# A change to a kernel

A Trainium2 kernel in Tile. Each change is traced through the code before it is run; then its result is given, and at the end why.

## The inputs

From the reference program:

~~~python
D_MODEL = 1024
BATCH = 1
SEQ = 512
DEPTH = 1
N_MEM = 256
NSA_WIDTH = D_MODEL // 2
HG_WIDTH = D_MODEL - NSA_WIDTH
NSA_HEAD_DIM = 64
NSA_HEADS = NSA_WIDTH // NSA_HEAD_DIM
NSA_KV_GROUPS = 2
NSA_HPG = NSA_HEADS // NSA_KV_GROUPS
CMP_BLOCK = 32
CMP_STRIDE = 16
CMP_HIDDEN = 256
SEL_BLOCK = 64
SEL_TOP_N = 16
WINDOW = 512
Q_BLOCK = 128
FORCE_BONUS = 1.0e4
HG_KEY_DIM = 128
HG_VAL_DIM = 128
HG_HEADS = HG_WIDTH // HG_VAL_DIM
HG_CHUNK = 64
XA_HEADS = 4
XA_HEAD_DIM = D_MODEL // XA_HEADS
MOE_GROUPS = 4
MOE_EXPERTS_PER_GROUP = 8
MOE_N_EXPERTS = MOE_GROUPS * MOE_EXPERTS_PER_GROUP
MOE_TOP_K = 2
MOE_D_FF = 512
MOE_BLOCK = 128
DEEPNORM_ALPHA = (2.0 * DEPTH) ** 0.25
DEEPNORM_BETA = (8.0 * DEPTH) ** -0.25
LN_EPS = 1e-5
RMS_EPS = 1e-6
NEG_INF = -1e30
NSA_Q_COLS = NSA_HEADS * NSA_HEAD_DIM
NSA_KV_COLS = NSA_KV_GROUPS * NSA_HEAD_DIM
NSA_GATE_COLS = NSA_HEADS * 3
HG_QF_COLS = HG_HEADS * HG_KEY_DIM
HG_IV_COLS = HG_HEADS * HG_VAL_DIM
~~~

The reference program's inputs, by name, type and shape:

~~~text
x: float32 [1, 512, 1024]
mem: float32 [1, 256, 1024]
w_in: float32 [1, 1024, 3352]
cmp_pe_k: float32 [1, 32, 64]
cmp_pe_v: float32 [1, 32, 64]
cmp_w1_k: float32 [1, 2048, 256]
cmp_w2_k: float32 [1, 256, 64]
cmp_w1_v: float32 [1, 2048, 256]
cmp_w2_v: float32 [1, 256, 64]
nsa_norm_g: float32 [1, 512]
hg_lb_logits: float32 [2, 512]
hg_norm_g: float32 [1, 128]
w_out: float32 [1, 1024, 1024]
ln1_g: float32 [1, 1024]
ln1_b: float32 [1, 1024]
xa_wq: float32 [1, 1024, 1024]
xa_wk: float32 [1, 1024, 1024]
xa_wv: float32 [1, 1024, 1024]
xa_wo: float32 [1, 1024, 1024]
ln2_g: float32 [1, 1024]
ln2_b: float32 [1, 1024]
moe_w_group: float32 [1, 1024, 4]
moe_b_group: float32 [1, 4]
moe_w_expert: float32 [1, 1024, 32]
moe_b_expert: float32 [1, 32]
moe_w_gate: float32 [1, 32, 1024, 512]
moe_w_up: float32 [1, 32, 1024, 512]
moe_w_down: float32 [1, 32, 512, 1024]
ln3_g: float32 [1, 1024]
ln3_b: float32 [1, 1024]
~~~

## The kernel

This version passes the check below. Parts that the changes do not touch are left out, as marked.

~~~python
from contextlib import ExitStack
from itertools import zip_longest
import numpy as np
import concourse.bacc as bacc
import concourse.bass as bass
import concourse.tile as tile
from concourse import mybir
from concourse.bass_utils import run_bass_kernel_spmd
F32 = mybir.dt.float32
F32R = mybir.dt.float32r
BF16 = mybir.dt.bfloat16
I32 = mybir.dt.int32
U8 = mybir.dt.uint8
AF = mybir.ActivationFunctionType
OP = mybir.AluOpType
AX = mybir.AxisListType
P = 128
S = 512
D = 1024
NT = S // P
KD = D // P
NEG = -1e30
ALPHA = 2.0 ** 0.25
LN_EPS = 1e-5
RMS_EPS = 1e-6
NE = 32
FF = 512
RING_B, RING_C = 5, 5
NOWHERE = 65536.0
COUNT = "an expert has 512 tokens at most"
FITS = "a block starts below the number of token-expert pairs, 1024"
def body(ctx, tc, A, out):
    nc = tc.nc
    V, SC, PO, PE, SP = nc.vector, nc.scalar, nc.gpsimd, nc.tensor, nc.sync
    const = ctx.enter_context(tc.tile_pool(name="const", bufs=1))
    lnp = ctx.enter_context(tc.tile_pool(name="lnp", bufs=4))
    psum = ctx.enter_context(tc.tile_pool(name="psum", bufs=1, space=bass.MemoryType.PSUM))
    cA = ctx.enter_context(ExitStack())
    cna = cA.enter_context(tc.tile_pool(name="cna", bufs=1))
    soft = cA.enter_context(tc.tile_pool(name="soft", bufs=2))
    strm = cA.enter_context(tc.tile_pool(name="strm", bufs=3))
    one = cA.enter_context(tc.tile_pool(name="one", bufs=1))
    res = cA.enter_context(tc.tile_pool(name="res", bufs=1))
    cR = ctx.enter_context(ExitStack())
    two = cR.enter_context(tc.tile_pool(name="two", bufs=1, side="right"))
    def slot(tag, name, shape, dt=F32):
        pool = res if tag[0] == "x" else one if tag[0] == "r" else two
        return pool.tile([P] + list(shape), dt, name=name, tag=tag)
    BANKS = {"ps": 4, "pj": 2, "ph": 2}
    turn = [0]
    def bank(name, tag=None):
        if tag is None:
            tag = ("ps", "pj", "ps", "ph", "ps", "pj", "ps", "ph")[turn[0] % 8]
            turn[0] += 1
        return psum.tile([P, 512], F32, name=name, tag=tag, bufs=BANKS[tag])
    def f(ap):
        return ap.bitcast(F32)
    def mm(o, l, r, start, stop):
        PE.matmul(o, l, r, start=start, stop=stop, skip_group_check=True)
    def mm3(o, lh, ll, rh, rl, start, stop):
        mm(o, lh, rh, start, False)
        mm(o, lh, rl, False, False)
        mm(o, ll, rh, False, stop)
    def parts(hi, lo, src, scale=None):
        if scale is None:
            SC.copy(hi, src)
            V.tensor_tensor(lo, src, f(hi), OP.subtract)
        else:
            SC.activation(hi, src, AF.Copy, scale=scale)
            V.scalar_tensor_tensor(lo, src, scale, f(hi), op0=OP.mult, op1=OP.subtract)
    SC.preload_act_table_set("natural_log_exp_and_others")
    xn = [slot(f"r{a}", f"xn{a}", [2, D]) for a in range(2)]
    for i in range(NT):
        (SP if i % 2 == 0 else SC).dma_start(xn[i // 2][:, i % 2, :], A["x"][0, i * P:(i + 1) * P, :])
    jmp = soft.tile([P, P], F32, name="jmp", tag="Pt")
    PO.iota(jmp, pattern=[[1, P]], base=0, channel_multiplier=-1, allow_small_or_imprecise_dtypes=True)
    ident = const.tile([P, P], F32, name="ident")
    V.tensor_scalar(ident, jmp, 0.0, None, op0=OP.is_equal)
    identb = cna.tile([P, P], BF16, name="identb")
    V.tensor_scalar(identb, jmp, 0.0, None, op0=OP.is_equal)
    maskb = cna.tile([P, P], BF16, name="maskb")
    V.tensor_scalar(maskb, jmp, 0.0, NEG, op0=OP.is_gt, op1=OP.mult)
    before = const.tile([P, P], BF16, name="before")
    V.tensor_scalar(before, jmp, 0.0, None, op0=OP.is_gt)
    onesb = const.tile([P, P], BF16, name="onesb")
    PO.memset(onesb, 1.0)
    ones = cna.tile([P, P], F32, name="ones")
    PO.memset(ones, 1.0)
    epsr = const.tile([P, 2], F32, name="epsr")
    PO.memset(epsr[:, 0:1], RMS_EPS)
    PO.memset(epsr[:, 1:2], LN_EPS)
    sm = soft.tile([48, P], F32, name="sm", tag="Pt")
    PO.memset(sm, 0.0)
    SP.dma_start(sm[0:8, :], A["hg_lb_logits"].rearrange("r (h k) -> (r h) k", k=P))
    SP.dma_start(sm[8:12, :], A["nsa_norm_g"].rearrange("o (c p) -> (o c) p", p=P))
    SP.dma_start(sm[12:13, :], A["hg_norm_g"])
    SP.dma_start(sm[16:32, :], A["cmp_pe_k"][0].rearrange("(j r) d -> j (r d)", r=2))
    SP.dma_start(sm[32:48, :], A["cmp_pe_v"][0].rearrange("(j r) d -> j (r d)", r=2))
    win = A["w_in"][0]
    def stream(todo, look=2, place={}, rows=(0, 1), in_order=0, on_dve=0):
        halves = [(n, a) for n in range(len(todo)) for a in range(2)]
        raws = {}
        for n in range(len(halves) + look):
            if n < len(halves):
                t, a = halves[n]
                w = sum(s.shape[1] for s in todo[t])
                raw = cna.tile([P, 4, w], F32, name="raw", tag="raw", bufs=3)
                c = 0
                for s in todo[t]:
                    SP.dma_start(raw[:, :, c:c + s.shape[1]], s[rows[a] * 512:(rows[a] + 1) * 512, :].rearrange("(k p) c -> p k c", p=P))
                    c += s.shape[1]
                raws[n] = raw
            if n >= look:
                raw = raws.pop(n - look)
                if n - look in place:
                    hl = slot(place[n - look], "hl", [2, 4, raw.shape[2]], F32R)
                else:
                    hl = strm.tile([P, 2, 4, raw.shape[2]], F32R, name="hl", tag="hl", bufs=3)
                cp = SC.copy(hl[:, 0], raw)
                if n - look < in_order:
                    tc.keep_in_program_order(cp)
                (V if n - look < on_dve else PO).tensor_tensor(hl[:, 1], raw, f(hl[:, 0]), OP.subtract)
                yield hl
    def proj_parts(ws, rhs, outs):
        for a in range(2):
            w = next(ws)
            for c, o in enumerate(outs):
                cs = slice(c * P, (c + 1) * P)
                for k in range(4):
                    n = 4 * a + k
                    mm3(o, w[:, 0, k, cs], w[:, 1, k, cs], rhs(0, n), rhs(1, n), n == 0, n == KD - 1)
                yield
    def proj_T(ws, rhs, outs):
        for _ in proj_parts(ws, rhs, outs):
            pass
    def proj_N(ws, lhs, outs, ends=None):
        for a in range(2):
            w = next(ws)
            for i, o in enumerate(outs):
                for k in range(4):
                    n = 4 * a + k
                    mm3(o, lhs(0, n, i), lhs(1, n, i), w[:, 0, k, :], w[:, 1, k, :], n == 0 and i % 2 == 0, n == KD - 1)
                if a == 1 and ends:
                    ends(i)
    def halves_of_banks(name, n, tag=None):
        bs = [bank(name, tag) for _ in range(n // 2)]
        return bs, [bs[i // 2][:, (i % 2) * 256:(i % 2) * 256 + 256] for i in range(n)]
    def cols(c, n):
        return win[:, c:c + n]
    c0 = 1304
    CF, CQ, CI, CG = c0 + 512, c0, c0 + 1024, c0 + 1536
    todo = [[cols(512, 256)], [cols(768, 128), cols(1024, 128)], [cols(0, 256)], [cols(256, 256)],
            [cols(896, 128), cols(1152, 128)], [cols(1280, 128)],
            [cols(CF, 256)], [cols(CF + 256, 256)], [cols(CQ, 256)], [cols(CQ + 256, 256)],
            [cols(CI, 256)], [cols(CI + 256, 256)], [cols(CG, 256)], [cols(CG + 256, 256)]]
    ws = stream(todo, in_order=2, on_dve=1)
    xT = [[slot(f"t{2 * r + a}", f"xT{r}{a}", [4, S], F32R) for a in range(2)] for r in range(2)]
    for i in range(NT):
        for a in range(2):
            ps = bank("pst")
            for k in range(4):
                PE.transpose(ps[:, k * P:(k + 1) * P], xn[i // 2][:, i % 2, (4 * a + k) * P:(4 * a + k + 1) * P], ident)
            ts = slice(i * P, (i + 1) * P)
            parts(xT[0][a][:, :, ts], xT[1][a][:, :, ts], ps.rearrange("p (k t) -> p k t", t=P))
    def x_rhs(r, n):
        return xT[r][n // 4][:, n % 4, :]
    def x_lhs(r, n, i):
        return xT[r][n // 4][:, n % 4, i * P:(i + 1) * P]
    CT = slot("r3", "CT", [2, 2, S])
    pk = [bank("psc") for _ in range(2)]
    proj_T(ws, x_rhs, pk)
    for s in range(2):
        for g in range(2):
            a = slice(g * 64, g * 64 + 64)
            SC.copy(CT[0:64, s, g, :], pk[s][a, :])
            V.tensor_copy(CT[64:128, s, g, 0:S - 1], pk[s][a, 1:S])
    KK = [slot(f"k{s}", f"KK{s}", [2, 2, S], F32R) for s in range(2)]
    pk = [bank("psk") for _ in range(2)]
    proj_T(ws, x_rhs, pk)
    for s in range(2):
        for g in range(2):
            a = slice(g * 64, g * 64 + 64)
            for r in range(2):
                b = slice(r * 64, r * 64 + 64)
                parts(KK[s][b, g, 0, :], KK[s][b, g, 1, :], pk[s][a, :])
    ps = bank("pssm")
    PE.transpose(ps[:, 0:48], sm, ident[:48, :48])
    smT = cna.tile([P, 48], F32, name="smT")
# ... lines 189 to 191 left out
    lbt = cna.tile([P, 4, 4], F32, name="lbt")
    l0, l1 = smT[:, 0:4], smT[:, 4:8]
    V.tensor_tensor(lbt[:, 0, :], l0, l1, OP.max)
    V.tensor_tensor(lbt[:, 1, :], l0, lbt[:, 0, :], OP.subtract)
    V.tensor_tensor(lbt[:, 2, :], l1, lbt[:, 0, :], OP.subtract)
    SC.activation(lbt[:, 1:3, :], lbt[:, 1:3, :], AF.Exp)
    V.tensor_tensor(lbt[:, 3, :], lbt[:, 1, :], lbt[:, 2, :], OP.add)
    V.reciprocal(lbt[:, 3, :], lbt[:, 3, :])
    lb = cna.tile([P, 2, 4], F32, name="lb")
    V.tensor_tensor(lb[:, 0, :], lbt[:, 1, :], lbt[:, 3, :], OP.mult)
    V.tensor_scalar(lb[:, 1, :], lb[:, 0, :], -1.0, 1.0, op0=OP.mult, op1=OP.add)
    lm = cna.tile([P, 8, P], U8, name="lm")
    xor = soft.tile([P, 2, P], I32, name="xor", tag="PT", bufs=3)
# ... lines 205 to 207 left out
    xf = soft.tile([P, 2, P], F32, name="xf", tag="PT", bufs=3)
# ... lines 209 to 215 left out
    QS = [slot(f"q{a}", f"QS{a}", [4, S], F32R) for a in range(2)]
    for pc in range(2):
        pq = [bank("psq") for _ in range(2)]
        proj_T(ws, x_rhs, pq)
        for cc in range(2):
            for r in range(2):
                a, b = slice(r * 64, r * 64 + 64), slice(64 - r * 64, 128 - r * 64)
                parts(QS[pc][a, 2 * cc + r, :], QS[pc][b, 2 * cc + r, :], pq[cc][a, :], 0.125)
    w1 = []
    for jq, tg in enumerate(("r0", "r1", "r2", "x1")):
        w1.append(slot(tg, f"w1{jq}", [2, 4, 256]))
        for s, nm in enumerate(("k", "v")):
            tc.keep_in_program_order(SP.dma_start(
                w1[jq][:, s], A[f"cmp_w1_{nm}"][0, jq * 512:(jq + 1) * 512, :].rearrange("(j p) c -> p j c", p=P)))
    VN = slot("r5", "VN", [2, NT * 256])
    CMs = VN[:, 1].rearrange("p (a c) -> p a c", a=2)
    VN = VN[:, 0].rearrange("p (i c) -> p i c", c=256)
    bs, os_ = halves_of_banks("psv", NT)
    proj_N(ws, x_lhs, os_)
    for n in range(2):
        SC.copy(VN[:, 2 * n:2 * n + 2, :], bs[n].rearrange("p (i c) -> p i c", c=256))
    pg = bank("psg")
    proj_T(ws, x_rhs, [pg])
    gT = soft.tile([24, S], F32, name="gT", tag="Pt")
    SC.copy(gT, pg[0:24, :])
    ps = bank("psg2")
    for i in range(NT):
        PE.transpose(ps[:, i * 24:(i + 1) * 24], gT[:, i * P:(i + 1) * P], ident[:24, :24])
    G = cna.tile([P, NT, 24], F32, name="G")
    V.tensor_scalar(G, ps[:, 0:96].rearrange("p (i c) -> p i c", c=24), -80.0, None, op0=OP.max)
    SC.activation(G, G, AF.Exp, scale=-1.0)
    V.tensor_scalar(G, G, 1.0, None, op0=OP.add)
    V.reciprocal(G, G)
# ... lines 249 to 251 left out
    for s in range(2):
        for g in range(2):
            win_v = CT[:, s, g, :].rearrange("p (a b) -> p a b", b=16)
            for jh in range(2):
                src = win_v[:, jh:jh + 31, 0:16:2].rearrange("p i j -> p j i")
                pe_b = peT[s][:, 8 * jh:8 * jh + 8].unsqueeze(2).to_broadcast([P, 8, 31])
                V.tensor_tensor(Bt[s][:, 8 * jh:8 * jh + 8, 32 * g:32 * g + 31], src, pe_b, OP.add)
    psc = bank("pscmp", "ph")
    spare = slot("x0", "cmp", [2048])
    w2 = []
    for s, nm in enumerate(("k", "v")):
# ... lines 263 to 271 left out
    hid = soft.tile([P, 2, 256], F32, name="hid", tag="PT", bufs=3)
# ... lines 273 to 275 left out
    V.tensor_scalar(hu, hu, 0.044715, 1.0, op0=OP.mult, op1=OP.add)
    V.tensor_tensor(hu, hu, hid, OP.mult)
    V.tensor_scalar(hu, hu, -20.0, None, op0=OP.max)
    SC.activation(hu, hu, AF.Exp, scale=-2.0 * float(np.sqrt(2.0 / np.pi)))
    V.tensor_scalar(hu, hu, 1.0, None, op0=OP.add)
    V.reciprocal(hu, hu)
    V.tensor_tensor(hid, hid, hu, OP.mult)
    ps = bank("pshT", "ph")
# ... lines 284 to 290 left out
    ps = bank("pskc", "ph")
    for c in range(2):
        mm(ps[:, 0:64], w2[0][:, c, :], hT[:, c, 0:64], c == 0, c == 1)
    KC = slot("r2", "KC", [2, 8, P], F32R)
# ... lines 295 to 299 left out
    VC = cna.tile([P, 2, 2, P], F32, name="VC")
    PO.memset(VC, 0.0)
    for g in range(2):
        ps = bank("psvc", "ph")
# ... lines 304 to 310 left out
    V.tensor_scalar(cval, cval, 0.0, None, op0=OP.is_ge)
    V.memset(cval[:, :, 31:32], 0.0)
    V.tensor_scalar(cneg, cval, -1.0, -NEG, op0=OP.add, op1=OP.mult)
    CC = slot("r3", "CC", [2, 2, S])
    ScT, PcT = CC[:, 0], CC[:, 1]
    for g in range(2):
        ps = bank("psct", "ph")
# ... lines 318 to 321 left out
    for i in range(NT):
        ps = bank("psc2", "ph")
# ... lines 324 to 326 left out
        st = soft.tile([P, 3, 8], F32, name="sct")
# ... lines 328 to 338 left out
        ps = bank("psc3", "ph")
# ... lines 340 to 344 left out
    ON = slot("x1", "ON", [4, S])
    def nsa_pair(hp, fill=None):
        g = hp // 2
        oT = bank("oT", "ps")
        PTs = {}
        for b in range(2):
            for r in range(2):
                h = 2 * hp + r
                Pt = soft.tile([P, 1280], F32, name="Pt")
                st = soft.tile([P, 3, 4], F32, name="st")
                for i in range(NT):
                    n = (i + 1) * P
                    nn = max(n, 256)
                    ps = bank("pss", "ps")
                    q_ = QS[g][:, h % 4, i * P:(i + 1) * P]
                    mm(ps[:, 0:nn], q_, KK[b][:, g, 0, 0:nn], True, False)
                    mm(ps[:, 0:nn], q_, KK[b][:, g, 1, 0:nn], False, False)
                    mm(ps[:, n - P:n], identb, maskb, False, True)
                    V.tensor_reduce(st[:, 0, i:i + 1], ps[:, 0:n], AX.X, OP.max, negate=True)
                    SC.activation(Pt[:, offp[i]:offp[i] + n], ps[:, 0:n], AF.Exp, bias=st[:, 0, i:i + 1],
                                  accum_out=st[:, 1, i:i + 1])
                if fill:
                    next(fill)
                V.reciprocal(st[:, 2, :], st[:, 1, :])
                V.tensor_tensor(st[:, 2, :], st[:, 2, :], G[:, :, 3 * h + 1 + b], OP.mult)
                for i in range(NT):
                    n = (i + 1) * P
                    V.tensor_scalar(Pt[:, offp[i]:offp[i] + n], Pt[:, offp[i]:offp[i] + n], st[:, 2, i:i + 1], None,
                                    op0=OP.mult)
                PT = soft.tile([P, 1280], F32, name="PT", bufs=3)
                for js in ((0,), (1, 3), (2,)):
                    ps = bank("pspt", "ps")
                    c = 0
                    for j in js:
                        for i in range(j, NT):
                            t = PE.transpose(ps[:, c:c + P], Pt[:, offp[i] + j * P:offp[i] + (j + 1) * P], ident)
                            if fill and i == 0:
                                tc.keep_in_program_order(t)
                            c += P
                    o0 = offt[js[0]]
                    (V.tensor_copy if js[0] == 1 else SC.copy)(PT[:, o0:o0 + c], ps[:, 0:c])
                PTs[r] = PT
                yield
            for j in range(NT):
                for r in range(2):
                    n = (NT - j) * P
                    mm(oT[r * 64:(r + 1) * 64, j * P:S], VN[:, j, b * P + g * 64:b * P + g * 64 + 64],
                       PTs[r][:, offt[j]:offt[j] + n], b == 0 and j == 0, False)
        mm(oT, VC[:, g, hp % 2, :], PcT[:, g, :], False, True)
        SC.copy(ON[:, hp, :], oT)
    Q0 = slot("x0", "Q0", [4, S])
    F_ = slot("r0", "F", [4, S])
    K_ = slot("r1", "K", [4, S])
    def hgrn_f():
        for c in range(2):
            pf = [bank("psf", "pj") for _ in range(2)]
            proj_T(ws, x_rhs, pf)
            hs = slice(2 * c, 2 * c + 2)
            for n in range(2):
                V.tensor_scalar(K_[:, 2 * c + n, :], pf[n], -43.0, None, op0=OP.max)
            SC.activation(K_[:, hs], K_[:, hs], AF.Exp, scale=-1.0)
            SC.activation(K_[:, hs], K_[:, hs], AF.Ln, bias=1.0)
            SC.activation(K_[:, hs], K_[:, hs], AF.Exp, scale=-1.0)
            for n in range(2):
                h = 2 * c + n
                V.tensor_scalar(K_[:, h], K_[:, h], 1.0, lb[:, 1, h:h + 1], op0=OP.min, op1=OP.mult)
                V.tensor_scalar(F_[:, h], K_[:, h], lb[:, 0, h:h + 1], None, op0=OP.add)
                V.tensor_scalar(K_[:, h], K_[:, h], lb[:, 1, h:h + 1], -1.0, op0=OP.subtract, op1=OP.mult)
    def hgrn_q():
        for c in range(2):
            pf = [bank("psq", "pj") for _ in range(2)]
            proj_T(ws, x_rhs, pf)
            for n in range(2):
                SC.copy(Q0[:, 2 * c + n], pf[n])
    HI = slot("r4", "HI", [NT, 512])
    def hgrn_i():
        for c in range(2):
            bs, os_ = halves_of_banks("psi", NT, "pj")
            proj_N(ws, x_lhs, os_)
            for n in range(2):
                SC.copy(HI[:, 2 * n:2 * n + 2, c * 256:(c + 1) * 256], bs[n].rearrange("p (i c) -> p i c", c=256))
    KL = K_
    OH = Q0
    def hgrn_head(h):
        ATT = cna.tile([P, 1280], F32, name="ATT", bufs=2)
        AD = ATT[:, 0:S].rearrange("p (a t) -> p a t", t=P)
        PO.memset(AD, 0.0)
        def level_out(n, lhs, rhs):
            ps = bank("psl", "ph")
            for a in range(4):
                ts = slice(a * P, (a + 1) * P)
                mm(ps[:, ts], lhs[:, ts], rhs[:, ts], a == 0, a == 3)
            V.copy_predicated(AD, lm[:, n, :].unsqueeze(1).to_broadcast([P, 4, P]),
                              ps.rearrange("p (a t) -> p a t", t=P))
        qu, kl, cm = QU[:, h], KL[:, h], F_[:, h]
        CM = CMs[:, h % 2]
        level_out(7, kl, Q0[:, h])
        for n in range(7):
# ... lines 443 to 452 left out
            cm = cn
            yield
        QK = soft.tile([P, 3, P], F32, name="QK", tag="Pt")
        Qx, Kx = QK[:, 0:2], QK[:, 2]
        SC.copy(Qx[:, 0, :], qu[:, 2 * P:3 * P])
        V.tensor_scalar(Qx[:, 1, :], qu[:, 3 * P:4 * P], cm[:, 2:3], None, op0=OP.mult)
        V.tensor_scalar(Kx, kl[:, 0:P], cm[:, 1:2], None, op0=OP.mult)
        qx = Qx.rearrange("p a t -> p (a t)")
        ps = bank("psx", "ph")
        mm(ps[:, 0:P], kl[:, 0:P], qu[:, P:2 * P], True, False)
        mm(ps[:, P:3 * P], Kx, qx, False, False)
        mm(ps[:, 3 * P:4 * P], kl[:, 2 * P:3 * P], qu[:, 3 * P:4 * P], False, True)
        ps2 = bank("psx2", "ph")
        mm(ps2[:, 0:2 * P], kl[:, P:2 * P], qx, True, True)
        SC.copy(ATT[:, 4 * P:8 * P], ps)
        SC.copy(ATT[:, 8 * P:10 * P], ps2[:, 0:2 * P])
        po = bank("pso", "ph")
        for j in range(NT):
            hi = HI[:, j, h * P:(h + 1) * P]
            mm(po[:, j * P:(j + 1) * P], hi, AD[:, j, :], j == 0, False)
            if j < 3:
                c = (4 * P, 8 * P, 7 * P)[j]
                mm(po[:, (j + 1) * P:S], hi, ATT[:, c:c + (3 - j) * P], False, j == 2)
        SC.copy(OH[:, h, :], po)
    QU = slot("r2", "QU", [4, S])
    def nsa(hp):
        for _ in nsa_pair(hp):
            pass
    def hgrn(*heads):
        for _ in zip_longest(*[hgrn_head(h) for h in heads]):
            pass
    nsa(0)
    hgrn_f()
    hgrn_q()
    hgrn_i()
    V.tensor_tensor(QU, Q0, F_, OP.mult)
    nsa(1)
    hgrn(0, 1)
    nsa(2)
    hgrn(2, 3)
    def rms(rr, pr, n):
        SC.activation(rr, pr, AF.Ln, scale=1.0 / n, bias=epsr[:, 0:1])
        SC.activation(rr, rr, AF.Exp, scale=-0.5)
    SQ = slot("r1", "SQ", [4, S])
    RR = slot("r4", "RR", [4, S])
    for h in range(4):
        PO.tensor_tensor(SQ[:, h], OH[:, h], OH[:, h], OP.mult)
        pr = bank("psr2", "ph")
        mm(pr, ones, SQ[:, h], True, True)
        rms(RR[:, h], pr, 128)
        V.scalar_tensor_tensor(OH[:, h, :], OH[:, h, :], hgg, RR[:, h], op0=OP.mult, op1=OP.mult)
    HG = slot("r0", "HG", [4, S])
    sg = slot("t3", "sg", [4, S])
    HH, HL = (slot(f"t{r}", f"HH{r}", [4, S], F32R) for r in range(2))
    def gates():
        for c in range(2):
            pf = [bank("psgt", "pj") for _ in range(2)]
            yield from proj_parts(ws, x_rhs, pf)
            for n in range(2):
                V.tensor_copy(HG[:, 2 * c + n, :], pf[n])
    fill = gates()
    for _ in nsa_pair(3, fill):
        next(fill, None)
    for _ in fill:
        pass
    for _ in ws:
        pass
    NH, NL = (slot(f"q{r}", f"NH{r}", [4, S], F32R) for r in range(2))
    pr = bank("psr")
    for c in range(4):
        sq = soft.tile([P, S], F32, name="sq", tag="PT", bufs=3)
        if c < 3:
            PO.tensor_tensor(sq, ON[:, c], ON[:, c], OP.mult)
        else:
            SC.activation(sq, ON[:, c], AF.Square)
        mm(pr, ones, sq, c == 0, c == 3)
    rr = soft.tile([P, S], F32, name="rr", tag="PT", bufs=3)
    rms(rr, pr, 512)
    for c in range(4):
        V.scalar_tensor_tensor(ON[:, c, :], ON[:, c, :], nsag[:, c:c + 1], rr, op0=OP.mult, op1=OP.mult)
        SC.copy(NH[:, c], ON[:, c])
        V.tensor_tensor(NL[:, c], ON[:, c], f(NH[:, c]), OP.subtract)
    for h in range(0, 4, 2):
        hs = slice(h, h + 2)
        V.tensor_scalar(sg[:, hs], HG[:, hs], -43.0, None, op0=OP.max)
        SC.activation(sg[:, hs], sg[:, hs], AF.Exp, scale=-1.0)
        SC.activation(sg[:, hs], sg[:, hs], AF.Ln, bias=1.0)
        SC.activation(sg[:, hs], sg[:, hs], AF.Exp, scale=-1.0)
        V.tensor_tensor(sg[:, hs], sg[:, hs], HG[:, hs], OP.mult)
        V.tensor_tensor(OH[:, hs], OH[:, hs], sg[:, hs], OP.mult)
        SC.copy(HH[:, hs], OH[:, hs])
        V.tensor_tensor(HL[:, hs], OH[:, hs], f(HH[:, hs]), OP.subtract)
    mix = [[HH, NH], [HL, NL]]
    def bcast_rows(t, names):
        for n, nm in enumerate(names):
            SP.dma_start(t[:, n, :], A[nm].to_broadcast([P, D]))
        return t
    stats = {}
    def statistics(xs, i, c, key, n):
        if (key, i) not in stats:
            stats[key, i] = lnp.tile([P, 4, 6], F32, name="bst")[:, 0:n, :]
        V.bn_stats(stats[key, i][:, c, :], xs)
    def residual(xs, ps, i, c, key):
        V.scalar_tensor_tensor(xs, xs, ALPHA, ps, op0=OP.mult, op1=OP.add)
        statistics(xs, i, c, key, 4)
    def moments(i, key):
        ag = lnp.tile([P, 4], F32, name="bag")
        mean, rs = ag[:, 0:1], ag[:, 2:3]
        V.bn_aggr(ag[:, 0:2], stats[key, i].rearrange("p a b -> p (a b)"))
        V.tensor_scalar(mean, mean, -1.0, None, op0=OP.mult)
        SC.activation(rs, ag[:, 1:2], AF.Ln, bias=epsr[:, 1:2])
        SC.activation(rs, rs, AF.Exp, scale=-0.5)
        return mean, rs, ag[:, 3:4]
    def normalise(xt, mean, rs, shift, gb, spare=False):
        if spare:
            V.tensor_tensor(shift, mean, rs, OP.mult)
            SC.activation(xt, xt, AF.Identity, scale=rs, bias=shift)
            PO.tensor_tensor(xt, xt, gb[:, 0, :], OP.mult)
            PO.tensor_tensor(xt, xt, gb[:, 1, :], OP.add)
        else:
            V.scalar_tensor_tensor(xt, xt, mean, gb[:, 0, :], op0=OP.add, op1=OP.mult)
            V.scalar_tensor_tensor(xt, xt, rs, gb[:, 1, :], op0=OP.mult, op1=OP.add)
    x1 = [slot(f"x{a}", f"x1{a}", [2, D]) for a in range(2)]
    for i in range(NT):
        SP.dma_start(x1[i // 2][:, i % 2, :], A["x"][0, i * P:(i + 1) * P, :])
    gb1 = bcast_rows(slot("r2", "gb1", [2, D]), ("ln1_g", "ln1_b"))
    def wcols(nm):
        return [[A[nm][0][:, c * 256:(c + 1) * 256]] for c in range(4)]
    def tok(x, i):
        return x[i // 2][:, i % 2, :]
    ws = stream(wcols("w_out"), rows=(1, 0))
    for c in range(4):
        bs, os_ = halves_of_banks("psm", NT)
        cs = slice(c * 256, (c + 1) * 256)
        proj_N(ws, lambda r, n, i: mix[r][n // 4][:, n % 4, i * P:(i + 1) * P], os_,
               lambda i: residual(tok(x1, i)[:, cs], os_[i], i, c, 1))
    for _ in ws:
        pass
    for i in range(NT):
        normalise(tok(x1, i), *moments(i, 1), gb1)
    mn = slot("r3", "mn", [2, D])
    for m in range(2):
        SP.dma_start(mn[:, m, :], A["mem"][0, m * P:(m + 1) * P, :])
    mT = [slot(f"r{4 + r}", f"mT{r}", [KD, 256], F32R) for r in range(2)]
    for m in range(2):
        for a in range(2):
            ps = bank("psmt")
            for k in range(4):
                PE.transpose(ps[:, k * P:(k + 1) * P], mn[:, m, (4 * a + k) * P:(4 * a + k + 1) * P], ident)
            ks, ts = slice(4 * a, 4 * a + 4), slice(m * P, (m + 1) * P)
            parts(mT[0][:, ks, ts], mT[1][:, ks, ts], ps.rearrange("p (k t) -> p k t", t=P))
    XV = [slot(f"r{r}", f"XV{r}", [2, D], F32R) for r in range(2)]
    ws = stream(wcols("xa_wv") + wcols("xa_wk") + wcols("xa_wq"))
    for c in range(4):
        bs, os_ = halves_of_banks("psxv", 2)
        proj_N(ws, lambda r, n, m: mT[r][:, n, m * P:(m + 1) * P], os_)
        cs = slice(c * 256, (c + 1) * 256)
        parts(XV[0][:, :, cs], XV[1][:, :, cs], bs[0].rearrange("p (m c) -> p m c", c=256))
    XK = [slot(f"k{r}", f"XK{r}", [KD, 256], F32R) for r in range(2)]
    for c in range(4):
        ps = [bank("psxk") for _ in range(2)]
        proj_T(ws, lambda r, n: mT[r][:, n, :], [p[:, 0:256] for p in ps])
        for n in range(2):
            parts(XK[0][:, 2 * c + n, :], XK[1][:, 2 * c + n, :], ps[n][:, 0:256])
    x1T = [[slot(f"t{2 * r + a}", f"x1T{r}{a}", [4, S], F32R) for a in range(2)] for r in range(2)]
    for i in range(NT):
        for a in range(2):
            ps = bank("pst")
            for k in range(4):
                PE.transpose(ps[:, k * P:(k + 1) * P], tok(x1, i)[:, (4 * a + k) * P:(4 * a + k + 1) * P], ident)
            ts = slice(i * P, (i + 1) * P)
            parts(x1T[0][a][:, :, ts], x1T[1][a][:, :, ts], ps.rearrange("p (k t) -> p k t", t=P))
    XO = []
    for h in range(4):
        XQ = slot(f"q{h % 2}", "XQ", [2, 2, S], F32R)
        pq = [bank("psxq", "pj") for _ in range(2)]
        proj_T(ws, lambda r, n: x1T[r][n // 4][:, n % 4, :], pq)
        for kk in range(2):
            parts(XQ[:, 0, kk, :], XQ[:, 1, kk, :], pq[kk], 1.0 / 16)
        Px = soft.tile([P, 1280], F32, name="Px", tag="Pt")[:, 0:1024].rearrange("p (i m) -> p i m", m=256)
        st = soft.tile([P, 3, 4], F32, name="st")
        for i in range(NT):
            ps = bank("psxs", "ps")
            for kk in range(2):
                n = 2 * h + kk
                ts = slice(i * P, (i + 1) * P)
                mm3(ps[:, 0:256], XQ[:, 0, kk, ts], XQ[:, 1, kk, ts], XK[0][:, n, :], XK[1][:, n, :], kk == 0, kk == 1)
            V.tensor_reduce(st[:, 0, i:i + 1], ps[:, 0:256], AX.X, OP.max, negate=True)
            SC.activation(Px[:, i, :], ps[:, 0:256], AF.Exp, bias=st[:, 0, i:i + 1], accum_out=st[:, 1, i:i + 1])
        V.reciprocal(st[:, 2, :], st[:, 1, :])
        V.tensor_tensor(Px, Px, st[:, 2, :].unsqueeze(2).to_broadcast([P, NT, 256]), OP.mult)
        PXT = [soft.tile([P, 1280], F32R, name=f"PXT{r}", tag="PT", bufs=3)[:, 0:1024].rearrange("p (m t) -> p m t", t=S)
               for r in range(2)]
        for m in range(2):
            ps = bank("psxp", "ph")
            for i in range(NT):
                PE.transpose(ps[:, i * P:(i + 1) * P], Px[:, i, m * P:(m + 1) * P], ident)
            parts(PXT[0][:, m, :], PXT[1][:, m, :], ps)
        xo = slot(f"r{2 + h}", "XO", [2, 2, S], F32R)
        for kk in range(2):
            n = 2 * h + kk
            ps = bank("psxo", "ph")
            for m in range(2):
                cs = slice(n * P, (n + 1) * P)
                mm3(ps, XV[0][:, m, cs], XV[1][:, m, cs], PXT[0][:, m, :], PXT[1][:, m, :], m == 0, m == 1)
            parts(xo[:, 0, kk, :], xo[:, 1, kk, :], ps)
        XO.append(xo)
    for _ in ws:
        pass
    cR.close()
    wsrc = [(e, kind, hf) for e in range(NE) for kind in "gud" for hf in range(2)]
    W = {}
    ringA = ctx.enter_context(tc.tile_pool(name="ringA", bufs=1, side="right", reuse_waits="tile"))
    ring = [(ringA, n) for n in range(8)]
    sent = [0]
    def next_place(shape, name):
        pool, place = ring[sent[0] % len(ring)]
        sent[0] += 1
        return pool.tile([P] + shape, F32, name=name, tag=f"w{place}")
    def pump(n=6):
        for e, kind, hf in wsrc[sent[0]:sent[0] + n]:
            t = next_place([2, D] if kind == "d" else [4, FF], f"w{kind}")
            if kind == "d":
                src = A["moe_w_down"][0, e, hf * 256:(hf + 1) * 256, :]
            else:
                src = A["moe_w_gate" if kind == "g" else "moe_w_up"][0, e, hf * 512:(hf + 1) * 512, :]
            SP.dma_start(t, src.rearrange("(k p) c -> p k c", p=P))
            W[e, kind, hf] = t
    def more(ctx, name, places):
        assert sent[0] == len(ring)
        pool = ctx.enter_context(tc.tile_pool(name=name, bufs=1, reuse_waits="tile"))
        ring.extend((pool, len(ring) + n) for n in range(places))
        pump(places)
    scratch = soft.tile([P, 1280], F32, name="scratch", tag="PT", bufs=3)
    wr = scratch[:, 0:288].rearrange("p (k c) -> p k c", c=36)
    br = scratch[:, 288:324]
    SP.dma_start(wr[:, :, 0:4], A["moe_w_group"][0].rearrange("(k p) c -> p k c", p=P))
    SP.dma_start(wr[:, :, 4:36], A["moe_w_expert"][0].rearrange("(k p) c -> p k c", p=P))
    SP.dma_start(br[:, 0:4], A["moe_b_group"].to_broadcast([P, 4]))
    SP.dma_start(br[:, 4:36], A["moe_b_expert"].to_broadcast([P, 32]))
    gbt = soft.tile([16, P], F32, name="gbt", tag="Pt")
    for n, nm in enumerate(("ln2_g", "ln2_b")):
        SP.dma_start(gbt[8 * n:8 * n + 8, :], A[nm].rearrange("o (k p) -> (o k) p", p=P))
    ps = bank("psgb", "ph")
    PE.transpose(ps[:, 0:16], gbt, ident[:16, :16])
    gcol, sums = scratch[:, 324:340], scratch[:, 340:412]
    V.tensor_copy(gcol, ps[:, 0:16])
    for n in (1, 0):
        t = wr if n == 0 else scratch[:, 412:700].rearrange("p (k c) -> p k c", c=36)
        V.tensor_tensor(t, wr, gcol[:, 8 * n:8 * n + 8].unsqueeze(2).to_broadcast([P, 8, 36]), OP.mult)
        V.tensor_reduce(sums[:, 36 * (1 - n):36 * (2 - n)], t.rearrange("p k c -> p c k"), AX.X, OP.add)
    ps = bank("pssum", "ph")
    mm(ps[:, 0:72], ones, sums, True, True)
    V.tensor_copy(sums, ps[:, 0:72])
    V.tensor_tensor(br, br, sums[:, 0:36], OP.add)
    route = Router(nc, lnp, scratch[:, 412:])
    gb2 = bcast_rows(slot("r0", "gb2", [2, D]), ("ln2_g", "ln2_b"))
    ws = stream(wcols("xa_wo"), place={7: "r1"})
    x2 = x1
    def o_lhs(r, n, i):
        return XO[n // 2][:, r, n % 2, i * P:(i + 1) * P]
    for c in range(2):
        bs, os_ = halves_of_banks("psm", NT)
        cs = slice(c * 256, (c + 1) * 256)
        proj_N(ws, o_lhs, os_, lambda i: residual(tok(x2, i)[:, cs], os_[i], i, c, 2))
    w4 = [next(ws) for _ in range(4)]
    for _ in ws:
        pass
    pump(8)
    x2d = ctx.enter_context(tc.tile_pool(name="x2d", bufs=1, space=bass.MemoryType.DRAM)).tile([S, D], F32, name="x2d")
    pslg = bank("pslg", "ph")
    def logits(i, a):
        xt = soft.tile([P, 1280], F32, name="x2T", tag="Pt")[:, 0:512].rearrange("p (k t) -> p k t", t=P)
        ps = bank("psxt", "pj")
        for k in range(4):
            PE.transpose(ps[:, k * P:(k + 1) * P], tok(x2, i)[:, (4 * a + k) * P:(4 * a + k + 1) * P], ident)
        SC.copy(xt, ps.rearrange("p (k t) -> p k t", t=P))
        for k in range(4):
            mm(pslg[:, i * 36:i * 36 + 36], xt[:, k, :], wr[:, 4 * a + k, :], a == 0 and i == 0 and k == 0, a == 1 and k == 3)
    for i in range(NT):
        logits(i, 0)
    for i in range(NT):
        ps = bank("psm", "ps")
        for c in range(2):
            for k in range(KD):
# ... lines 738 to 746 left out
        V.scalar_tensor_tensor(lg, lg, rs, br, op0=OP.mult, op1=OP.add)
# ... lines 748 to 753 left out
class Router:
    def __init__(self, nc, pool, scratch):
        self.nc = nc
        used = [0]
        def t(n, shape, dt=F32):
            return pool.tile([P] + shape, dt, name=n, bufs=1)
        def s(n):
            used[0] += n
            return scratch[:, used[0] - n:used[0]]
# ... lines 763 to 775 left out
    def __call__(self, i0, i1):
        V, s, k = self.nc.vector, slice(i0, i1), i1 - i0
        def bc(ap, n):
            return ap[:, s].unsqueeze(2).to_broadcast([P, k, n])
        def row(ap, n):
            return ap.unsqueeze(1).to_broadcast([P, k, n])
        def first(vals, mx, n, oh, after=None):
            t = self.tmp[:, s, 0:n]
            V.tensor_tensor(t, vals, bc(mx, n), OP.is_equal)
            V.scalar_tensor_tensor(t, t, -float(n), row(self.io[:, 0:n], n), op0=OP.mult, op1=OP.add)
            V.tensor_reduce(self.idx[:, s], t, AX.X, OP.min)
            V.tensor_tensor(oh[:, s], row(self.ion[n], n), bc(self.idx, n), OP.is_equal)
            if after is not None:
                V.tensor_tensor(after, row(self.ion[n], n), bc(self.idx, n), OP.is_gt)
# ... lines 790 to 803 left out
def moe(ctx, tc, A, out, x2, x2d, env):
    nc = tc.nc
    V, SC, PO, PE, SP = nc.vector, nc.scalar, nc.gpsimd, nc.tensor, nc.sync
    bank, ident, before, onesb, f = (env[k] for k in ("bank", "ident", "before", "onesb", "f"))
    tok, mm, pump, W, route, epsr = (env[k] for k in ("tok", "mm", "pump", "W", "route", "epsr"))
    env["more"](ctx, "ringB", RING_B)
    mc = ctx.enter_context(tc.tile_pool(name="mc", bufs=1, reuse_waits="tile"))
    XG = mc.tile([P, KD, 1088], F32, name="XG")
    regs = mc.tile([1, 4, 32], I32, name="regs")
    row = mc.tile([P, 2, NT], I32, name="row")
    cnt = mc.tile([P, 2, 32], F32, name="cnt")
    to = mc.tile([64, NE], I32, name="to")
    base = mc.tile([P, 8], F32, name="base")
    weight = mc.tile([P, 2, NT], F32, name="weight")
    ms = ctx.enter_context(tc.tile_pool(name="ms", bufs=1, reuse_waits="tile"))
    cG = ExitStack()
    gp = cG.enter_context(tc.tile_pool(name="gp", bufs=1, reuse_waits="tile"))
    c128 = gp.tile([P, 9], F32, name="c128")
    PO.iota(c128, pattern=[[P, 9]], base=0, channel_multiplier=0, allow_small_or_imprecise_dtypes=True)
    ios = gp.tile([P, P], BF16, name="ios")
    PO.iota(ios, pattern=[[1, P]], base=0, channel_multiplier=0, allow_small_or_imprecise_dtypes=True)
    tid = gp.tile([P, NT, 2], BF16, name="tid")
# ... lines 826 to 829 left out
    psr = bank("psr", "ph")
# ... lines 831 to 840 left out
    pos = gp.tile([P, 2, NT, 32], F32, name="pos")
    d = gp.tile([P, 2, NT], F32, name="d")
    V.tensor_tensor(pos, oh, psr[:, 0:128].rearrange("p (i e) -> p i e", e=32).unsqueeze(1).to_broadcast([P, 2, NT, 32]), OP.mult)
    V.tensor_reduce(d, pos, AX.X, OP.add)
    ge = gp.tile([P, 9, 2 * NT], F32, name="ge")
    V.tensor_tensor(ge, d.rearrange("p n i -> p (n i)").unsqueeze(1).to_broadcast([P, 9, 2 * NT]),
                    c128.unsqueeze(2).to_broadcast([P, 9, 2 * NT]), OP.is_ge)
    sl = gp.tile([P, 2 * NT], F32, name="sl")
# ... lines 849 to 851 left out
    ohs = gp.tile([P, 2 * NT, P], BF16, name="ohs")
    tc_ = gp.tile([P, 2 * NT, 8, 2], BF16, name="tc")
    ps = bank("psid", "ph")
# ... lines 855 to 861 left out
    idx = gp.tile([P, 8], I32, name="idx")
    t2 = gp.tile([P, 8, 2], F32, name="t2")
# ... lines 864 to 866 left out
    for c in range(8):
        xg = gp.tile([P, D], F32, name="xg", bufs=8)
# ... lines 869 to 879 left out
    bi = gp.tile([P, 8], I32, name="bi")
    PO.iota(bi, pattern=[[64, 8]], base=0, channel_multiplier=1)
    V.tensor_copy(base, bi)
    tf = gp.tile([64, 2, NE], F32, name="tf")
# ... lines 884 to 887 left out
    def bc(ap, n):
        return ap.unsqueeze(2).to_broadcast([P, NT, n])
    gs, gw, ex = (gp.tile([P, NT], F32, name=f"r{n}") for n in range(3))
# ... lines 891 to 898 left out
    V.tensor_scalar(w1, ex, 1.0, None, op0=OP.add)
# ... lines 900 to 904 left out
    yd = ctx.enter_context(tc.tile_pool(name="yd", bufs=1, space=bass.MemoryType.DRAM)).tile([2 * S, D], F32, name="yd")
    scattered = []
    def scatter(Y, idx):
        t = PO.indirect_dma_start(out=yd, out_offset=bass.IndirectOffsetOnAxis(ap=idx, axis=0), in_=Y, in_offset=None,
                                  bounds_check=2 * S - 1, oob_is_err=False)
        for o in scattered:
            tc.declare_no_dep(t.ins, o, reason="rows of other slots")
        scattered.append(t.ins)
    def gate_up(e, xe, hs, M):
        w = 1024 * M // P
        C = [slice(q * M, q * M + M) for q in range(P // M)]
        ps = bank("psgu", "pj")
# ... lines 917 to 923 left out
        hs = hs[P - 2 * M:P, :]
        SC.activation(hs, gate, AF.Silu)
        V.tensor_tensor(hs, hs, up, OP.mult)
    def down(e, hs, hT, Y, idx, M):
        w = 1024 * M // P
        o = P - 2 * M
# ... lines 930 to 934 left out
        ps = bank("psy", "ph")
# ... lines 936 to 943 left out
    def results():
        return ms.tile([P, D], F32, name="Y", bufs=3)
    def later(tag):
        return ms.tile([P, 512], F32, name=tag)
    def reg(n, e, top, **kw):
        return nc.values_load(regs[0:1, n, e:e + 1], min_val=0, max_val=top, skip_runtime_bounds_check_because=FITS, **kw)
    def at(off, n):
        if isinstance(off, int):
            return slice(off, off + n)
        return bass.ds(nc.s_assert_within(off, 0, 1088 - n, skip_runtime_bounds_check_because=FITS), n)
    def rows(e, b):
        bs = ms.tile([P, 2], F32, name="bs")
        if isinstance(b, int):
            V.tensor_copy(bs[:, 0:1], base[:, b + 1:b + 2])
        else:
            V.tensor_copy(bs[:, 0:1], base[:, bass.ds(nc.s_assert_within(b + 1, 1, 7, skip_runtime_bounds_check_because=COUNT), 1)])
        V.tensor_tensor(bs[:, 1:2], cnt[:, 0, e:e + 1], bs[:, 0:1], OP.is_le)
        V.tensor_tensor(bs[:, 0:1], cnt[:, 1, e:e + 1], bs[:, 0:1], OP.add)
        idx = ms.tile([P, 1], I32, name="idx", bufs=4)
        V.scalar_tensor_tensor(idx, bs[:, 1:2], NOWHERE, bs[:, 0:1], op0=OP.mult, op1=OP.add)
        return idx
    def gather(xe, off, n):
        V.tensor_copy(xe, XG[:, :, at(off, n)])
        return xe
    def later_block(e, off, b, Y, M):
        t = later("oh")
        xe = gather(later("ox")[:, 0:KD * M].rearrange("p (k t) -> p k t", t=M), off + (b * 64 + 64), M)
        gate_up(e, xe, t[:, 0:256], M)
        down(e, t[:, 0:256], t[:, 256:512], Y, rows(e, b), M)
    def later_blocks(e):
        last = reg(2, e, 2)
        with tc.If(last > 0):
            off, full = reg(0, e, 1024), reg(1, e, 6)
            y = ms.tile([P, D], F32, name="oy")
# ... lines 978 to 986 left out
    def by_size(n, do, *args):
        with tc.If(n > 0) as large:
            do(*args, 64)
        with large.Else():
            do(*args, 32)
    def slots(e):
        xe = ms.tile([P, KD, 64], F32, name="xe")
        return gather(xe, reg(0, e, 1024, engines=[mybir.EngineType.DVE]) if e else 0, 64)
    xe = slots(0)
    for e in range(NE):
        n = reg(3, e, 1)
        hs, hT = (ms.tile([P, 256], F32, name=t) for t in ("hs", "hT"))
# ... lines 999 to 1003 left out
        if e % 2 == 0:
            Y = results()
        by_size(n, down, e, hs, hT, Y[e % 2 * 64:e % 2 * 64 + 64, :], to[:, e:e + 1])
        pump(2)
    place = env["next_place"]
# ... lines 1009 to 1017 left out
    for i in range(NT):
        xt = tok(x3, i)
        st = ms.tile([P, 4], F32, name="st", bufs=4)
# ... lines 1021 to 1026 left out
        SC.activation(xt, xt, AF.Identity, bias=mean)
        PO.tensor_tensor(xt, xt, gb3[:, 0, :], OP.mult)
        SC.activation(var, var, AF.Sqrt, scale=1.0 / D, bias=epsr[:, 1:2])
# ... lines 1030 to 1032 left out
def count_blocks(V, pool, regs, cnt):
    c, first = cnt[0:1, 0], cnt[0:1, 1]
    V.tensor_copy(regs[:, 0, :], first)
    ov = pool.tile([1, 4, 32], F32, name="ov")
    full, left, last, more32 = (ov[:, n] for n in range(4))
    V.tensor_scalar(full, c, 128.5, None, op0=OP.is_ge)
# ... lines 1039 to 1041 left out
    V.tensor_scalar(last, left, 64.5, None, op0=OP.is_ge)
    V.scalar_tensor_tensor(last, left, 96.5, last, op0=OP.is_ge, op1=OP.add)
    V.tensor_scalar(more32, c, 32.5, None, op0=OP.is_ge)
    for n, o in enumerate((full, last, more32)):
        V.tensor_copy(regs[:, 1 + n, :], o)
ARGS = ["x", "mem", "w_in", "cmp_pe_k", "cmp_pe_v", "cmp_w1_k", "cmp_w2_k", "cmp_w1_v", "cmp_w2_v", "nsa_norm_g",
# ... lines 1048 to 1050 left out
def build(nc, shapes):
    aps = {n: nc.dram_tensor(f"in_{n}_dram", shapes[n], F32, kind="ExternalInput").ap() for n in ARGS}
    o = nc.dram_tensor("out_0_dram", (1, S, D), F32, kind="ExternalOutput").ap()
    with tile.TileContext(nc) as tc, ExitStack() as ctx:
        pass
        body(ctx, tc, aps, o)
def kernel(**inputs):
    arrays = {n: np.ascontiguousarray(inputs[n]) for n in ARGS}
    nc = bacc.Bacc("TRN2", target_bir_lowering=False, num_devices=1)
    build(nc, {n: a.shape for n, a in arrays.items()})
    r = run_bass_kernel_spmd(nc, [{f"in_{n}_dram": a for n, a in arrays.items()}], core_ids=[0])
    return r.results[0]["out_0_dram"]
~~~

## The check

Each version is built for the chip and then run in the instruction-level simulator with its race detector on. The run must end, and the outputs must be finite and agree with the reference within bounds. A version can fail by a data race, a semaphore race, a deadlock, NaN or inf, wrong values, a read of memory that it has not written, or a refusal by the build. The simulator fills memory that was never written with NaN and refuses most reads of bytes that still belong to an earlier tile. Tile gives a tile its slot at its first write; tiles of one tag take their slots in the order in which the code first writes them, while other ready work may be reordered; a deadlock over slots is found when the kernel is built.

## Change 1, to the kernel above

~~~diff
--- before.py
+++ after.py
@@ -26,6 +26,7 @@
 NE = 32
 FF = 512
 RING_B, RING_C = 5, 5
+EARLY, FILLS = 6, (1, 1, 2, 2)
 NOWHERE = 65536.0
 COUNT = "an expert has 512 tokens at most"
 FITS = "a block starts below the number of token-expert pairs, 1024"
@@ -97,8 +98,8 @@
     SP.dma_start(sm[16:32, :], A["cmp_pe_k"][0].rearrange("(j r) d -> j (r d)", r=2))
     SP.dma_start(sm[32:48, :], A["cmp_pe_v"][0].rearrange("(j r) d -> j (r d)", r=2))
     win = A["w_in"][0]
-    def stream(todo, look=2, place={}, rows=(0, 1), in_order=0, on_dve=0):
-        halves = [(n, a) for n in range(len(todo)) for a in range(2)]
+    def stream(todo, look=2, place={}, halves=None, in_order=0, on_dve=0):
+        halves = halves or [(n, a) for n in range(len(todo)) for a in range(2)]
         raws = {}
         for n in range(len(halves) + look):
             if n < len(halves):
@@ -107,7 +108,7 @@
                 raw = cna.tile([P, 4, w], F32, name="raw", tag="raw", bufs=3)
                 c = 0
                 for s in todo[t]:
-                    SP.dma_start(raw[:, :, c:c + s.shape[1]], s[rows[a] * 512:(rows[a] + 1) * 512, :].rearrange("(k p) c -> p k c", p=P))
+                    SP.dma_start(raw[:, :, c:c + s.shape[1]], s[a * 512:(a + 1) * 512, :].rearrange("(k p) c -> p k c", p=P))
                     c += s.shape[1]
                 raws[n] = raw
             if n >= look:
@@ -489,6 +490,17 @@
     nsa(1)
     hgrn(0, 1)
     nsa(2)
+    HG = slot("q0", "HG", [4, S])
+    SG = slot("t3", "SG", [4, S])
+    def gates():
+        for c in range(2):
+            pf = [bank("psgt", "pj") for _ in range(2)]
+            yield from proj_parts(ws, x_rhs, pf)
+            for n in range(2):
+                V.tensor_copy(HG[:, 2 * c + n, :], pf[n])
+    fill = gates()
+    for _ in range(EARLY):
+        next(fill)
     hgrn(2, 3)
     def rms(rr, pr, n):
         SC.activation(rr, pr, AF.Ln, scale=1.0 / n, bias=epsr[:, 0:1])
@@ -501,23 +513,56 @@
         mm(pr, ones, SQ[:, h], True, True)
         rms(RR[:, h], pr, 128)
         V.scalar_tensor_tensor(OH[:, h, :], OH[:, h, :], hgg, RR[:, h], op0=OP.mult, op1=OP.mult)
-    HG = slot("r0", "HG", [4, S])
-    sg = slot("t3", "sg", [4, S])
-    HH, HL = (slot(f"t{r}", f"HH{r}", [4, S], F32R) for r in range(2))
-    def gates():
+    HH, HL, NH = (slot(f"t{r}", f"mix{r}", [4, S], F32R) for r in range(3))
+    NL = slot("q1", "NL", [4, S], F32R)
+    def wcols(nm):
+        return [[A[nm][0][:, c * 256:(c + 1) * 256]] for c in range(4)]
+    def gated():
+        for h in range(0, 4, 2):
+            hs = slice(h, h + 2)
+            V.tensor_scalar(SG[:, hs], HG[:, hs], -43.0, None, op0=OP.max)
+            SC.activation(SG[:, hs], SG[:, hs], AF.Exp, scale=-1.0)
+            SC.activation(SG[:, hs], SG[:, hs], AF.Ln, bias=1.0)
+            SC.activation(SG[:, hs], SG[:, hs], AF.Exp, scale=-1.0)
+            V.tensor_tensor(SG[:, hs], SG[:, hs], HG[:, hs], OP.mult)
+            V.tensor_tensor(OH[:, hs], OH[:, hs], SG[:, hs], OP.mult)
+            SC.copy(HH[:, hs], OH[:, hs])
+            V.tensor_tensor(HL[:, hs], OH[:, hs], f(HH[:, hs]), OP.subtract)
+    wo_ = stream(wcols("w_out"), halves=[(0, 1), (1, 1), (0, 0), (1, 0), (2, 1), (2, 0), (3, 1), (3, 0)])
+    om = [halves_of_banks("psm", NT, ("pj", "ph", None, None)[c])[1] if c < 2 else None for c in range(4)]
+    def out_half(c, hi, lo, first, ends=None):
+        w = next(wo_)
+        if om[c] is None:
+            om[c] = halves_of_banks("psm", NT)[1]
+        for i, o in enumerate(om[c]):
+            ts = slice(i * P, (i + 1) * P)
+            for k in range(4):
+                mm3(o, hi[:, k, ts], lo[:, k, ts], w[:, 0, k, :], w[:, 1, k, :], first and k == 0 and i % 2 == 0,
+                    not first and k == 3)
+            if ends:
+                ends(i)
+            yield
+    def fills():
+        n = 0
+        for _ in fill:
+            n += 1
+            yield
+        gated()
+        for _ in ws:
+            pass
         for c in range(2):
-            pf = [bank("psgt", "pj") for _ in range(2)]
-            yield from proj_parts(ws, x_rhs, pf)
-            for n in range(2):
-                V.tensor_copy(HG[:, 2 * c + n, :], pf[n])
-    fill = gates()
-    for _ in nsa_pair(3, fill):
-        next(fill, None)
-    for _ in fill:
+            yield from out_half(c, HH, HL, True)
+    fl = fills()
+    STEPS = iter(FILLS)
+    def steps():
+        for n in FILLS:
+            for _ in range(n):
+                next(fl)
+            yield
+    for _ in nsa_pair(3, steps()):
         pass
-    for _ in ws:
+    for _ in fl:
         pass
-    NH, NL = (slot(f"q{r}", f"NH{r}", [4, S], F32R) for r in range(2))
     pr = bank("psr")
     for c in range(4):
         sq = soft.tile([P, S], F32, name="sq", tag="PT", bufs=3)
@@ -532,17 +577,6 @@
         V.scalar_tensor_tensor(ON[:, c, :], ON[:, c, :], nsag[:, c:c + 1], rr, op0=OP.mult, op1=OP.mult)
         SC.copy(NH[:, c], ON[:, c])
         V.tensor_tensor(NL[:, c], ON[:, c], f(NH[:, c]), OP.subtract)
-    for h in range(0, 4, 2):
-        hs = slice(h, h + 2)
-        V.tensor_scalar(sg[:, hs], HG[:, hs], -43.0, None, op0=OP.max)
-        SC.activation(sg[:, hs], sg[:, hs], AF.Exp, scale=-1.0)
-        SC.activation(sg[:, hs], sg[:, hs], AF.Ln, bias=1.0)
-        SC.activation(sg[:, hs], sg[:, hs], AF.Exp, scale=-1.0)
-        V.tensor_tensor(sg[:, hs], sg[:, hs], HG[:, hs], OP.mult)
-        V.tensor_tensor(OH[:, hs], OH[:, hs], sg[:, hs], OP.mult)
-        SC.copy(HH[:, hs], OH[:, hs])
-        V.tensor_tensor(HL[:, hs], OH[:, hs], f(HH[:, hs]), OP.subtract)
-    mix = [[HH, NH], [HL, NL]]
     def bcast_rows(t, names):
         for n, nm in enumerate(names):
             SP.dma_start(t[:, n, :], A[nm].to_broadcast([P, D]))
@@ -576,17 +610,14 @@
     for i in range(NT):
         SP.dma_start(x1[i // 2][:, i % 2, :], A["x"][0, i * P:(i + 1) * P, :])
     gb1 = bcast_rows(slot("r2", "gb1", [2, D]), ("ln1_g", "ln1_b"))
-    def wcols(nm):
-        return [[A[nm][0][:, c * 256:(c + 1) * 256]] for c in range(4)]
     def tok(x, i):
         return x[i // 2][:, i % 2, :]
-    ws = stream(wcols("w_out"), rows=(1, 0))
-    for c in range(4):
-        bs, os_ = halves_of_banks("psm", NT)
+    for c, half in ((0, 0), (1, 0), (2, 1), (2, 0), (3, 1), (3, 0)):
         cs = slice(c * 256, (c + 1) * 256)
-        proj_N(ws, lambda r, n, i: mix[r][n // 4][:, n % 4, i * P:(i + 1) * P], os_,
-               lambda i: residual(tok(x1, i)[:, cs], os_[i], i, c, 1))
-    for _ in ws:
+        for _ in out_half(c, *((HH, HL, True) if half else (NH, NL, False)),
+                          None if half else lambda i: residual(tok(x1, i)[:, cs], om[c][i], i, c, 1)):
+            pass
+    for _ in wo_:
         pass
     for i in range(NT):
         normalise(tok(x1, i), *moments(i, 1), gb1)
~~~

### Trace

1. The diff, hunk by hunk.
 - Constants: `EARLY, FILLS = 6, (1, 1, 2, 2)`.
 - `stream`: `rows` becomes `halves`, a list of (tile, half) pairs; the DMA source is indexed by `a` itself.
 - After `nsa(2)`: `HG` moves from tag r0 to q0, `SG` takes t3, and six steps of `gates()` run before `hgrn(2, 3)`, on two "pj" banks.
 - After the RR loop: `HH, HL, NH` on t0, t1, t2 and `NL` on q1; `gated()`; `wo_`; `om` with "pj" for c=0 and "ph" for c=1; `out_half`; `fills`; `steps`. `nsa_pair(3, steps())` consumes them.
 - The later gating block, `mix` and the `w_out` stream go; the `w_out` loop now runs six half products.

2. `gates()` counted by hand. The `yield` of `proj_parts` lies inside `for c, o`, so each pair of outputs gives 2 x 2 = 4 yields, 8 in all. Calls 1 to 4 run c=0. Call 5 copies c=0 into HG, creates the c=1 banks and does a=0, o=0. Call 6 does a=0, o=1. Two yields remain, and the two "pj" banks stay open through `hgrn(2, 3)`. The printed banks of `hgrn_head` and the RR loop are "ph". Lines 443 to 452 are left out, so nothing is concluded about them.

3. Does HG in q0 overwrite live queries? `QS[0]` holds q0 and is read in `nsa_pair` as `QS[g]` with `g = hp // 2`, so there by hp 0 and 1 only. HG is first written after `nsa(2)`, and both tiles have 4 x 512 four-byte elements. `QS[1]` in q1 is read last by `nsa_pair(3)`; NL is written after it. Both closed by `g = hp // 2`.

4. Do SG, HH, HL or NH displace xT too early? xT uses t0 to t3, and its last reads are the gate products. `fills` exhausts `fill` before calling `gated()`, and call 9 of the generator copies c=1 into HG. SG, HH and HL are first written after that, NH later still. HG has all four columns by then, written by the two rounds of `V.tensor_copy(HG[:, 2 * c + n, :], pf[n])`. The new reads of OH follow its normalisation in the RR loop. Every operand of `gated()` is SBUF on ScalarE or VectorE. Closed.

5. Generator lengths. `nsa_pair(3, ...)` calls `next(fill)` four times (b=0,1; r=0,1), and `steps()` yields four times. Those advance `fl` by 1+1+2+2 = 6. `fills` yields 2 for the gates and 4+4 for `out_half`, 10 in all, so no `StopIteration` occurs. Then `for _ in fl: pass` completes the first halves of c=0 and c=1. `STEPS` is unused.

6. The order of `w_out`. `wo_` gives (0,1),(1,1),(0,0),(1,0),(2,1),(2,0),(3,1),(3,0). The consumers are c=0,1 with HH (rows 512 up), then (0,0),(1,0),(2,1),(2,0),(3,1),(3,0). These agree, and HH, the hgrn part, meets rows 512 to 1023 as `rows=(1, 0)` with `mix` did before. Eight halves, eight `next(wo_)`. `ws` is drained first; at most three raw tiles are live per step with `look=2`. Closed.

7. PSUM flags in `out_half`. `first and k == 0 and i % 2 == 0` starts each bank once. The other half of the bank then meets clear bits and overwrites, as the Trainium skill's "PSUM — Partial Sum Buffer" states for disjoint columns. The second pass has no start and accumulates. Nothing else may enter the bank between the passes, so each bank must remain allocated throughout.

8. How long are they allocated? `om[0]` is `halves_of_banks("psm", 4, "pj")`: two tiles, and `BANKS["pj"]` is 2, so the whole tag. `om[1]` takes both "ph" banks. The last readers are the `residual(tok(x1, i)[:, cs], om[c][i], i, c, 1)` calls, after the NH/NL half. During `nsa_pair(3)` oT and its temporaries use "ps", four banks, so they do not collide.

9. Which bank does `pr = bank("psr")` get? It has no tag, and comes after `for _ in fl: pass`. Its tag follows `turn[0] % 8`. Untagged calls in printed code:
 - `pst`: 4 x 2 = 8, total 8.
 - `psc`: 2, total 10.
 - `psk`: 2, total 12.
 - `pssm`: 1, total 13.
 - `psq` in the QS loop: 2 x 2, total 17.
 - `psv`: 4 // 2 = 2, total 19.
 - `psg` and `psg2`: total 21.
 The compression banks that are printed all name "ph", nsa names "ps", `hgrn_f`, `hgrn_q`, `hgrn_i` and `gates` name "pj", the heads and `psr2` name "ph". `om` makes no untagged call for c<2, and None for c≥2 is deferred. So `pr` draws entry 21 % 8 = 5, which is "pj".

10. Is a "pj" slot free for `pr`? Both went to `om[0]` when its first products were written, earlier than `mm(pr, ones, sq, c == 0, c == 3)`. A release needs the residuals of c=0. These need `out_half(0, NH, NL, False)`, which reads NH and NL; those are made from `rr`, and `rms(rr, pr, 512)` reads `pr`. The chain is: `pr` waits for `om[0]`, `om[0]` waits for NH, NH waits for `rr`, `rr` waits for `pr`. Reordering ready work cannot break it, since first writes within a tag keep code order. In the old code "pj" served only the gates by then, already copied out, so the same draw was harmless.

11. Could unprinted lines shift the draw? Parts between lines 189 and 344 are left out. One or more untagged calls there could move entry 5 to another. Entry 6 or 4 is "ps" and would be free; entry 7 or 3 is "ph", held by `om[1]`, and would form the same cycle. No printed line points to such a call, and the printed neighbours in the compression part all name "ph". The count of 21 stands on the printed lines.

12. Remaining uses. `om[2]` and `om[3]` draw untagged banks after c=0 and c=1 have been read, and `wcols` is still defined for its later uses. The removed `mix` has no printed reader left.

13. Weighing: the slots, stream order and PSUM flags close. The cycle of step 10 is met on every schedule if the printed count holds, and it is found when the kernel is built, before any value exists. The forecast is a deadlock over the "pj" banks, with unprinted untagged calls the only way round it.

Verdict before the run: it deadlocks (chance of passing: 9 in 100).

### Result

The version deadlocked.

~~~text
DeadlockException: Deadlock detected!
Tile x11_2903 (needed by I-2906, InstDMACopy from kernel.py::611) is waiting for a slot of tag 'x1' of pool 'res' (bufs=1); all of that tag's slots are held by ON_871.
Tile sq_2884 (needed by I-2885, InstActivation from kernel.py::572) is waiting for a slot of tag 'PT' of pool 'soft' (bufs=3); all of that tag's slots are held by sq_2875, sq_2878, sq_2881.
Tile psr_2874 (needed by I-2877, InstMatmult from kernel.py::60) is waiting for a slot of tag 'pj' of pool 'psum' (bufs=2); all of that tag's slots are held by psm_2500, psm_2501.
Tile hl_3094 (needed by I-3095, InstTensorCopy from kernel.py::120) is waiting for a slot of tag 'hl' (without tag= or offset=, a tile's tag is its name) of pool 'strm' (bufs=3); all of that tag's slots are held by hl_2913, hl_2978, hl_3039.
Tile psm_3043 (needed by I-3068, InstMatmult from kernel.py::60) is waiting for a slot of tag 'ph' of pool 'psum' (bufs=2); all of that tag's slots are held by psm_2502, psm_2503.
Tile raw_3329 (needed by I-3330, InstDMACopy from kernel.py::111) is waiting for a slot of tag 'raw' (without tag= or offset=, a tile's tag is its name) of pool 'cna' (bufs=3); all of that tag's slots are held by raw_2976, raw_3037, raw_3092.
If the tiles on a line above must be live at the same time, raise bufs= for their tag or give some of them another tag.
  line 1091, in kernel: build(nc, {n: a.shape for n, a in arrays.items()})
  line 1085, in build: with tile.TileContext(nc) as tc, ExitStack() as ctx:
~~~

## Trying a fix

Steps 9 and 10 found this fault: `psr_2874` waits for tag 'pj', bufs=2, held by `psm_2500` and `psm_2501`, the banks of `om[0]`. A repair has to give `pr` a tag outside 'pj' and 'ph'; 'ps' has four banks, which `nsa_pair(3)` frees.

~~~diff
--- before.py
+++ after.py
@@ -564,5 +564,5 @@
     for _ in fl:
         pass
-    pr = bank("psr")
+    pr = bank("psr", "ps")
     for c in range(4):
         sq = soft.tile([P, S], F32, name="sq", tag="PT", bufs=3)
~~~

With `pr` on 'ps', the norm finishes, NH and NL are written, and the residuals free `om[0]` and `om[1]`. Later untagged draws shift by one: `om[2]` takes 'pj' and 'ps', `om[3]` takes 'ph' and 'ps', each first written after its tag's holders have their last half product. The waits on ON, 'PT', 'hl' and 'raw' follow from the same stall. What remains is a fault hidden behind it, or a left-out user of the shifted draws. Chance of passing: 86 in 100.

The patched version passed the check.

The pass confirms that the wait of `pr` for a "pj" bank was the whole deadlock and that no second fault lay behind it; the patched version was not run on a chip. The patch cures the fault and adds no order. It keeps every part of the change and gives up only the rotation's draw for `pr`, so later untagged calls draw one entry earlier. Another tag for `pr` is one repair, not the only one, as "has to" suggests: keeping `om[0]` off "pj", or delaying its first products until after `pr` has been read, would also break this cycle. Neither was run.

## Why change 1 failed

The rule comes from the code and the message: a tile waits until a slot of its tag is released, and a release that needs the waiting tile's own result never comes. Before the change the same untagged draw was safe, because `V.tensor_copy(HG[:, 2 * c + n, :], pf[n])` had already read the last "pj" banks, and nothing that freed them depended on `pr`.

On a chip. The build stops while the instructions are being ordered, so no program exists and nothing reaches a chip.

The trace in hindsight. Steps 8 to 10 decided it, and they hold. Step 9 rested on lines left out between `sm` and `ON`, as step 11 said; the message settles that doubt, since it shows `pr` asking for "pj". The pass of the patched version supports steps 3 to 7, on the HG and NL placement, the generator lengths, the order of the `w_out` halves and the start flags, because it keeps them all.

To carry over. When a change holds every slot of a tag across later work, find each tile of that tag that is first written in that span, including those that an untagged `bank()` call draws from the rotation, and check that none waits on a slot whose release depends on its own result.
